# A change to a kernel

A Trainium2 kernel in raw Bass. Each change is traced through the code before it is run; then its result is given, and at the end why.

## The inputs

From the reference program:

~~~python
D_MODEL = 1024
BATCH = 1
SEQ = 512
DEPTH = 2
HEAD_DIM = 64
ROPE_THETA = 10000.0
NORM_EPS = 1e-6
D_FF = 4 * D_MODEL
Q_BLOCK = 128
A_HEADS = D_MODEL // (2 * HEAD_DIM)
IDX_HEADS = 4
DSA_TOPK = 256
B_HEADS = D_MODEL // (2 * HEAD_DIM)
B_KV_GROUPS = 2
CMP_BLOCK = 32
CMP_STRIDE = 16
CMP_HIDDEN = 256
SLC_BLOCK = 64
SLC_TOPN = 16
WINDOW = 512
C_HEADS = D_MODEL // (2 * HEAD_DIM)
EVEN_SPLITS = (A_HEADS * HEAD_DIM, HEAD_DIM, HEAD_DIM, IDX_HEADS * HEAD_DIM, HEAD_DIM, IDX_HEADS, B_HEADS * HEAD_DIM, 6 * B_KV_GROUPS * HEAD_DIM, 3 * B_HEADS)
EVEN_IN = sum(EVEN_SPLITS)
EVEN_MIX = (A_HEADS + B_HEADS) * HEAD_DIM
ODD_MIX = C_HEADS * 2 * HEAD_DIM
ODD_IN = 3 * ODD_MIX
DEPTH_2 = 1
GRID_W = 64
N_META = 16
EPS = 1e-6
NA_HEADS = 8
NA_HEAD_DIM = 64
NA_WIDTH = NA_HEADS * NA_HEAD_DIM
NA_WIN_H = 8
NA_WIN_W = 16
HG_HEADS = 4
HG_DK = 128
HG_DV = 128
HG_KDIM = HG_HEADS * HG_DK
HG_VDIM = HG_HEADS * HG_DV
HG_CHUNK = 16
D_FF_2 = 4 * D_MODEL
IN_COLS = sum(IN_SPLIT)
def setup_inputs(seed=0):
    out = dict(first_inputs(seed))
    for name, value in second_inputs(seed + 1).items():
        if name != "x":
            out[name + "_2"] = value
    return out
def setup_inputs(seed=0):
    import zlib
    import numpy as np
    out = dict(_drawn_inputs(seed))
    spreads = {}
    factors = {'even_cmp_pe': 7.324,
     'odd_lambda': 8.0,
     'hg_norm_2': 3.653,
     'na_rpb_2': 8.0,
     'hg_lb_logits_2': 5.391}
    for name, (base, spread) in spreads.items():
        noise = np.random.default_rng([zlib.crc32(name.encode()), seed]).standard_normal(out[name].shape)
        drawn = base * np.exp(spread * noise) if base else spread * noise
        out[name] = jnp.asarray(drawn.astype(out[name].dtype))
    for name, factor in factors.items():
        out[name] = (out[name] * factor).astype(out[name].dtype)
    return out
~~~

## The kernel

This version passes the check below. Parts that the changes do not touch are left out, as marked.

~~~python
import math
from contextlib import ExitStack
import numpy as np
import concourse.bass as bass
from concourse import mybir
F32 = mybir.dt.float32
BF16 = mybir.dt.bfloat16
U8 = mybir.dt.uint8
R32 = mybir.dt.float32r
ALU = mybir.AluOpType
ACT = mybir.ActivationFunctionType
AX = mybir.AxisListType
T = 512
D = 1024
NT = 4
KT = 8
META = 16
# ... lines 18 to 65 left out
class Signal:
# ... lines 67 to 69 left out
    def next(self, *names):
        self.n += self.by
        for name in names:
            assert Signal.counting or self.n <= self.values[name], name
            if Signal.counting:
                self.values[name] = self.n
        return self.sem, self.by
    def at(self, name):
        return self.sem, 1 if Signal.counting else self.values[name]
    def now(self, back=0):
        return self.sem, max(self.n - back * self.by, 1)
# ... lines 81 to 86 left out
def run(*programs):
    for p in programs:
        for _ in p:
            pass
def beside(main, other, n):
    for _ in main:
        for _ in range(n):
            next(other, None)
        yield
    for _ in other:
        yield
def build(nc, ins, out):
    ctx = ExitStack()
    with ctx:
        def sb(name, shape, dt=F32):
            return ctx.enter_context(nc.sbuf_tensor(name, shape, dt))[tuple(slice(None) for _ in shape)]
# ... lines 103 to 107 left out
        banks = ctx.enter_context(nc.psum_tensor("banks", [128, 8, 512], F32))[:, :, :]
        bank = [banks[:, i, :] for i in range(8)]
        h = sb("h", [128, NT, D])
        rows = sb("rows", [NROWS, 128])
        ident = sb("k_c_ident", [128, 128])
# ... lines 113 to 119 left out
        uMl = sb("uMl", [128, KT, META], R32)
        STG = [sb(f"stg{i}", [128, 2048]) for i in range(2)]
        WH = [sb(f"wh{i}", [128, 2048], R32) for i in range(2)]
        WL = [sb(f"wl{i}", [128, 2048], R32) for i in range(2)]
        ARENA = 17920
        arena_at = nc.sbuf_base
        big = sb("big", [128, ARENA])
        hTr = nc.alloc_sbuf_tensor_at("hTr", [128, 16384], R32, offset=arena_at)[:, :]
        cols = sb("cols", [128, 128])
# ... lines 129 to 136 stand in the diff
        cosT = sb("k_c_cos", [128, T])
        sinT = sb("k_c_sin", [128, T])
        rotm = sb("k_c_rot", [128, 128])
# ... lines 140 to 143 left out
        winm = sb("k_c_win", [128, 64])
        lb = sb("lb", [128, 2, 2, 4])
        xs = [big[:, ARENA - (i + 1) * D:ARENA - i * D] for i in range(NT)]
        def region(at, shape):
            n = int(np.prod(shape[1:]))
            assert at + n <= ARENA, (at, shape)
            v = big[0:shape[0], at:at + n]
            return v.rearrange("p (a b) -> p a b", b=shape[2]) if len(shape) == 3 else v
        def regions(at, *shapes):
            views = []
            for shape in shapes:
                views.append(region(at, shape))
                at += int(np.prod(shape[1:]))
            return views, at
# ... lines 158 to 165 left out
        win_in, zero_in, pad_in = signal("win_in", 16), signal("zero_in", 16), signal("pad_in", 16)
        bias_in = [signal(f"bias_in{i}", 16) for i in range(2)]
        hgain_in, stored = signal("hgain_in", 16), signal("stored", 16)
        p_mm, p_turn, p_rot = signal("p_mm"), signal("p_turn"), signal("p_rot")
        p_score, p_flip, p_out, p_cmp, p_hg = [signal(n) for n in ("p_score", "p_flip", "p_out", "p_cmp", "p_hg")]
        a_hi, a_sq, a_part, a_keep, a_rope = [signal(n) for n in ("a_hi", "a_sq", "a_part", "a_keep", "a_rope")]
        a_up, a_exp, a_flip, a_misc, a_hg = [signal(n) for n in ("a_up", "a_exp", "a_flip", "a_misc", "a_hg")]
        v_lo, v_add, v_part, v_keep, v_rope = [signal(n) for n in ("v_lo", "v_add", "v_part", "v_keep", "v_rope")]
        v_norm, v_up, v_max, v_prob, v_top = [signal(n) for n in ("v_norm", "v_up", "v_max", "v_prob", "v_top")]
        v_misc, v_hg = signal("v_misc"), signal("v_hg")
        g_pow, g_cos, g_up, g_misc, g_hg = [signal(n) for n in ("g_pow", "g_cos", "g_up", "g_misc", "g_hg")]
# ... lines 177 to 185 left out
        def tm_piece(key, name, k0, c0, raw=False):
# ... lines 187 to 191 left out
        for k0 in (0, 4):
# ... lines 193 to 206 left out
        for c in range(2):
            src = ins["even_w_out"][:, c * 512:(c + 1) * 512]
# ... lines 209 to 253 left out
        def take(pe, key):
            kts, ncols, _, raw = SPEC[key]
            if Signal.counting:
                ORDER.append(key)
                if not raw:
                    SPLITS.append(key)
            if raw:
                pe.wait_ge(*piece_in[ORDER.index(key) % 2].at(key))
                return stage_of(key).rearrange("p (k n) -> p k n", n=ncols)
            pe.wait_ge(*v_lo.at(key))
            return [x.rearrange("p (k n) -> p k n", n=ncols) for x in halves_of(key)]
        at_split = {}
        def split(e, key, ahead=1):
# ... lines 267 to 297 left out
        def products(pe, outp, pairs, start, stop):
            n = len(pairs)
            for k, (lh, ll, rh, rl) in enumerate(pairs):
                for m, (x, y) in enumerate(((lh, rh), (lh, rl), (ll, rh))):
                    t = pe.matmul(outp, x, y, start=(start and k == 0 and m == 0), stop=(stop and k == n - 1 and m == 2))
            return t
        def tokens(k, t0, n):
            if t0 == T:
                return uMh[:, k, 0:n], uMl[:, k, 0:n]
            return uTh[:, k, t0:t0 + n], uTl[:, k, t0:t0 + n]
        def fm(pe, outp, w, c0, tag, n0=0, n=T):
            wh, wl = w
            for k in range(KT):
                if tag is not None:
                    pe.wait_ge(*v_part.at((tag, k)))
                t = products(pe, outp, [(wh[:, k, c0:c0 + 128], wl[:, k, c0:c0 + 128], *tokens(k, n0, n))],
                             k == 0, k == KT - 1)
            return t
        def tm(pe, outp, w, t0, part, ncols, k0):
            wh, wl = w
            return products(pe, outp, [(*tokens(k0 + k, t0, part), wh[:, k, 0:ncols], wl[:, k, 0:ncols])
                                       for k in range(4)], k0 == 0, k0 == 4)
# ... lines 320 to 336 left out
        def act_norm(act, tag, gname, g0):
            act.wait_ge(*v_misc.at("cols"))
            for k in range(KT):
                act.wait_ge(*p_turn.at((tag, k)))
                act.activation(uTh[:, k, 0:T], bank[k], ACT.Copy, scale=col(gname, g0 + k)).then_inc(*a_part.next((tag, k)))
            yield
# ... lines 343 to 350 left out
        def dve_norm_twice(dve, tag, gname, g0):
# ... lines 352 to 374 left out
        def pool_norm(pool, tag, twice=False):
            for i in range(NT):
                pool.wait_ge(*v_norm.at((tag, "ms", i)))
                pool.tensor_tensor(nrm[:, i, 5:6], nrm[:, i, 4:5], half[:, 0:1], ALU.pow).then_inc(*g_pow.next((tag, i)))
                if twice:
                    pool.wait_ge(*v_norm.at((tag, "ms2", i)))
                    pool.tensor_tensor(nrm[:, i, 8:9], nrm[:, i, 7:8], half[:, 0:1], ALU.pow).then_inc(
                        *g_pow.next((tag, "2", i)))
            yield
        def pe_add(pe, tag, lhs, nk, ready, free, banks=range(8)):
# ... lines 385 to 400 left out
        def act_add(act, tag, nk, norm=None, gain=False, scratch=None):
# ... lines 402 to 415 left out
        def dve_add(dve, tag, nk, norm=None, gain=False, banks=range(8)):
# ... lines 417 to 494 left out
                def free(pe, c, i):
                    if q < 3:
                        pe.wait_ge(*a_up.at((tag, "relu", q + 1, c * 4 + i)))
                    else:
                        pe.wait_ge(*v_add.at(((tag, "down", 2), c, i)))
# ... lines 500 to 517 left out
        def pool_mlp(pool, tag):
            for q in range(4):
                yield from pool_up(pool, tag, q)
# ... lines 521 to 603 left out
        (qaT, kaT, va, qiT, kiT, qbT, kcT, ksT, vsb, kwT, vcT, vw), at = regions(
            0, [128, 4, T], [128, T], [128, 4, 64], [128, 2, T], [128, T], [128, 4, T], [128, T], [128, T],
            [128, 4, 128], [128, T], [128, T], [128, 4, 128])
# ... lines 607 to 610 left out
        (X_0, X_1, cH, cG, w2s, kcc, vcc), _ = regions(X0, [128, 2, T], [128, 2, T], [128, 4, 62], [128, 4, 62],
                                                      [128, 4, 64], [128, 32], [128, 8, 64])
        X = (X_0, X_1)
# ... lines 614 to 1131 left out
            def free(pe, c, i):
                if c:
                    pe.wait_ge(*v_part.at(("dsa", 3)))
                elif i == 0:
                    pe.wait_ge(*v_rope.at("qa3"))
                else:
                    pe.wait_ge(*a_exp.at(("even", N_UNITS - 1 if i == 3 else N_UNITS - 2, 1)))
            return pe_add(pe, ("out0",), lhs, 8, ready, free, OUT0_BANKS)
        (QT, KTt, V, OQ, lm, lamb, lv, subg, PD0, PD1, PD2, TD0, TD1), _ = regions(
            0, [128, 8, T], [128, 8, T], [128, 4, D], [128, 2, T], [128, 128], [128, 256], [128, 4], [128, 1],
            [128, 528], [128, 528], [128, 528], [128, 528], [128, 528])
# ... lines 1143 to 1223 left out
            dve.tensor_tensor(uMl, meta_y, uMh.bitcast(F32), ALU.subtract).then_inc(*v_part.next("meta"))
# ... lines 1225 to 1308 left out
        def dve_dr(dve):
            for m in range(len(DR) + 1):
# ... lines 1311 to 1313 left out
                if m:
                    name, _, _, dest, _ = DR[m - 1]
# ... lines 1316 to 1350 left out
        def dve_diff_max(dve, n):
            hh, i = DIFF[n]
            for c in range(2):
                dve.wait_ge(*p_score.at(("diff", n, c)))
                dve.tensor_reduce(small[n % 16][:, c:c + 1], diff_bank(n, c)[:, 0:(i + 1) * 128], AX.X, ALU.max,
                                  negate=True).then_inc(*v_max.next(("diff", n, c)))
        def act_diff_exp(act, n):
            hh, i = DIFF[n]
            w, m = (i + 1) * 128, small[n % 16]
            for c in range(2):
# ... lines 1361 to 1366 left out
                act.activation(diff_p(n, c)[:, 0:w], diff_bank(n, c)[:, 0:w], ACT.Exp, bias=m[:, c:c + 1],
                               accum_out=m[:, 2 + c:3 + c]).then_inc(*a_exp.next(("diff", n, c)))
# ... lines 1369 to 1457 left out
        def pe_diff(pe):
            N = len(DIFF)
# ... lines 1460 to 1475 left out
        def act_diff(act):
            N = len(DIFF)
# ... lines 1478 to 1493 left out
        def dve_diff(dve):
            N = len(DIFF)
# ... lines 1496 to 1521 left out
        def pe_out1(pe):
# ... lines 1523 to 1526 left out
            def free(pe, c, i):
                if c:
                    pe.wait_ge(*v_part.at(("rows", 7)))
                elif i < 2:
                    pe.wait_ge(*v_rope.at("dq7"))
# ... lines 1532 to 1542 stand in the diff
            for f in range(4):
                if f % 2 == 0:
                    w = take(pe, ("nq", f // 2))
                t = fm(pe, bank[f % 4], w, f % 2 * 128, "n4" if f == 0 else None)
                t.then_inc(*p_mm.next(("nq", f), *([("free", ("nq", f // 2))] if f % 2 else [])))
                yield
        def dve_nq(dve):
            for f in range(4):
# ... lines 1551 to 1556 stand in the diff
            for f in range(4):
                if f % 2 == 0:
                    split("act", ("nq", f // 2))
                else:
                    act.wait_ge(*p_mm.at(("nq", f)))
                    act.activation(nq[:, f, :], bank[f][:, ::-1], ACT.Copy, scale=0.125).then_inc(*a_keep.next(("nq", f)))
                yield
        def kept(f, name):
            return (a_keep if f % 2 else v_keep).at((name, f))
        def pe_nk(pe):
            for f in range(4):
                if f % 2 == 0:
                    w = take(pe, ("nk", f // 2))
                pe.wait_ge(*kept(f, "nq"))
                fm(pe, bank[f], w, f % 2 * 128, None).then_inc(*p_mm.next(("nk", f)))
                t = fm(pe, bank[4 + f][:, 0:META], w, f % 2 * 128, None, T, META)
                t.then_inc(*p_mm.next(("nk", f, "meta"), *([("free", ("nk", f // 2))] if f % 2 else [])))
                yield
        def dve_nk(dve):
            for f in range(4):
                if f % 2 == 0:
# ... lines 1578 to 1584 stand in the diff
                if f % 2 == 0:
                    split("act", ("nk", f // 2))
# ... lines 1587 to 1635 stand in the diff
            pool.dma_start(pad.rearrange("h a b -> (h a) b"), ins["c_zero"]).then_inc(*zero_in.next("zero"))
            pool.wait_ge(*zero_in.at("zero"))
# ... lines 1638 to 1767 stand in the diff
            sets = []
            for d in range(2):
                views, at = regions(at, *[[128, T if c == 1 or (c == 0 and d) else T + META] for c in range(3)])
                sets.append(views)
            FQK.append(sets)
        assert at <= HG1
# ... lines 1774 to 1777 left out
        def dve_bounds(dve):
            dve.tensor_tensor(lb[:, :, 0, :], lg[:, :, 1, :], lg[:, :, 0, :], ALU.subtract)
            dve.tensor_tensor(lb[:, :, 1, :], lg[:, :, 0, :], lg[:, :, 1, :], ALU.subtract).then_inc(*v_hg.next("lb0"))
            dve.wait_ge(*a_hg.at("lb"))
            dve.tensor_scalar(lb, lb, 1.0, None, ALU.add).then_inc(*v_hg.next("lb1"))
            dve.wait_ge(*v_hg.now())
            dve.reciprocal(lb, lb).then_inc(*v_hg.next("lb"))
            yield
        def act_bounds(act):
# ... lines 1787 to 1854 stand in the diff
        def pe_z_free(pe, hd, x):
            n = 4 * hd + x - 2
            if n < 0:
                pe.wait_ge(*v_hg.at(("hq", 3)))
            elif n % 4 == 3:
                pe.wait_ge(*v_hg.at((n // 4, "diag")))
            else:
                pe.wait_ge(*a_hg.at((n // 4, "k", n % 4)))
        def pe_gates(pe, hd):
            wh, wl = take(pe, ("z", hd))
            for x, (d, c0, n) in enumerate(GATES):
                b = z_bank(hd, x)[:, 0:n]
                pe_z_free(pe, hd, x)
                for k in range(KT):
# ... lines 1869 to 1871 left out
                    if k == KT - 1:
                        t.then_inc(*p_mm.next(("z", hd, x), *([("free", ("z", hd))] if x == 2 else [])))
# ... lines 1874 to 1889 left out
        def act_gates(act, hd):
            split("act", ("z", hd))
            for x, (d, c0, n) in enumerate(GATES):
                F_, Q_, K_ = FQK[hd % 2][d]
# ... lines 1894 to 1913 left out
        def dve_gates(dve, hd):
            split("dve", ("z", hd))
            for x, (d, c0, n) in enumerate(GATES):
                F_, Q_, K_ = FQK[hd % 2][d]
# ... lines 1918 to 1936 left out
        def pool_gates(pool, hd):
            for x in range(3):
# ... lines 1939 to 1943 left out
                if x == 2:
                    F_, Q_, K_ = FQK[hd % 2][0]
# ... lines 1946 to 1958 left out
        def pe_levels(pe, hd):
            for li in range(7):
                for d in range(2):
                    F_, Q_, K_ = FQK[hd % 2][d]
# ... lines 1963 to 1993 left out
        def pool_levels(pool, hd):
            for li in range(7):
                for d in range(2):
# ... lines 1997 to 2002 left out
                    qv = pairs(Q_, T, m)[:, :, qs, :]
# ... lines 2004 to 2132 left out
            dve.tensor_tensor(oh, oh, r.unsqueeze(2).to_broadcast([128, 4, 128]), ALU.mult).then_inc(*v_hg.next((hd, "on")))
# ... lines 2134 to 2253 left out
        def pe_out2(pe):
            def ready(pe, g):
                pe.wait_ge(*v_part.at(("mix", g * 4 + 3)))
            def free(pe, c, i):
                pe.wait_ge(*v_part.at(("mix", 3)))
# ... lines 2259 to 2297 left out
        def pe_program(pe):
            pe.wait_ge(*rows_in.at("rows"))
            pe.wait_ge(*ident_in.at("ident"))
            pe.transpose(bank[7][:, 0:NROWS], rows[:, :], ident[0:NROWS, 0:NROWS]).then_inc(*p_turn.next("cols"))
# ... lines 2302 to 2309 left out
            for x in range(3):
                pe_er(pe, *divmod(2 + x, 3))
            run(pe_compressed(pe), pe_even(pe))
            run(pe_norm(pe, "n1"), pe_mlp(pe, "mlp0", "n1"))
# ... lines 2314 to 2320 stand in the diff
        def act_program(act):
            engine["act"], at_split["act"] = act, 0
            run(act_squares(act, "n0"))
            split("act", ORDER[0], 0)
            run(act_norm(act, "n0", "mix_norm_g", 0), act_rope(act, r_index))
# ... lines 2326 to 2331 left out
            act_er(act, 1)
            run(act_even(act), act_add(act, ("out0",), 8, "n1", False, (P[3], P[4])))
            run(act_norm(act, "n1", "mlp_norm_g", 0), act_mlp(act, "mlp0", "n2"))
# ... lines 2335 to 2342 stand in the diff
            run(act_norm(act, "n5", "norm_mlp_2", 0), act_mlp(act, "mlp2", "final"))
        def dve_program(dve):
            engine["dve"], at_split["dve"] = dve, 0
# ... lines 2346 to 2349 left out
            split("dve", ORDER[0], 0)
# ... lines 2351 to 2353 left out
            split("dve", ("w1", 0, 0))
            run(dve_gate(dve), dve_rope(dve, r_query, dve_query_hook))
            dve_er(dve, 0)
            split("dve", ("w1", 1, 1))
            dve_gelu(dve)
            run(dve_compressed(dve), dve_even(dve), dve_add(dve, ("out0",), 8, "n1", False, OUT0_BANKS))
            run(dve_norm(dve, "n1", "mlp_norm_g", 0), dve_mlp(dve, "mlp0", "n2"))
            run(dve_norm(dve, "n2", "mix_norm_g", 8), dve_meta(dve), dve_values(dve), dve_lambda(dve))
# ... lines 2362 to 2369 stand in the diff
            run(dve_norm(dve, "n5", "norm_mlp_2", 0), dve_mlp(dve, "mlp2", "final"), dve_final(dve))
        def pool_program(pool):
            pool.dma_start(big[:, X0 + 1792:X0 + 1920], ins["c_causal"]).then_inc(*masks_in.next("masks"))
            pool.dma_start(big[:, X0 + 1920:X0 + 2048], ins["c_cmp"]).then_inc(*masks_in.next("masks"))
            pool.wait_ge(*v_misc.at("half"))
            run(pool_norm(pool, "n0"))
            pool.wait_ge(*masks_in.at("masks"))
            pool.wait_ge(*ident_in.at("ident"))
            pool.tensor_copy(causal, big[:, X0 + 1792:X0 + 1920])
            pool.tensor_copy(cmpm, big[:, X0 + 1920:X0 + 2048])
            pool.tensor_copy(identb, ident).then_inc(*g_misc.next("masks"))
            pool.wait_ge(*piece_in[1].at(ORDER[1]))
            pool.dma_start(big[:, X0:X0 + 1792], ins["c_lev"]).then_inc(*lev_in.next("lev"))
            pool.wait_ge(*lev_in.at("lev"))
            pool.tensor_copy(lev, big[:, X0:X0 + 1792]).then_inc(*g_misc.next("lev"))
# ... lines 2385 to 2390 left out
            run(pool_norm(pool, "n1"), pool_mlp(pool, "mlp0"), pool_norm(pool, "n2"), pool_lambda(pool))
            run(pool_meta(pool), pool_diff(pool))
# ... lines 2393 to 2400 stand in the diff
            pool.wait_ge(*p_turn.at(("n5", 7)))
            pool.dma_start(fgain, bass.AP(ins["norm_final_2"].tensor, 0, [[0, 128], [1, D]])).then_inc(*gain_in.next("final"))
            run(pool_mlp(pool, "mlp2"), pool_norm(pool, "final"))
# ... lines 2404 to 2428 left out
def kernel(**inputs):
# ... lines 2430 to 2435 left out
    for n, a in arrays.items():
        ins[n] = nc.dram_tensor(n, a.shape, mybir.dt.from_np(a.dtype), kind="ExternalInput").ap()
# ... lines 2438 to 2448 left out
~~~

## The check

Each version is built for the chip and then run in the instruction-level simulator with its race detector on. The run must end, and the outputs must be finite and agree with the reference within bounds. A version can fail by a data race, a semaphore race, a deadlock, NaN or inf, wrong values, a read of memory that it has not written, or a refusal by the build. The simulator fills memory that was never written with NaN and refuses most reads of bytes that still belong to an earlier tile.

## Change 1, to the kernel above

~~~diff
--- before.py
+++ after.py
@@ -129,8 +129,10 @@
         lev = sb("lev", [128, 14 * 128], U8)
         nrm = sb("nrm", [128, NT, 16])
         small = [sb(f"sm{i}", [128, 16]) for i in range(16)]
-        P = [sb(f"p{i}", [128, 528]) for i in range(5)]
-        TT = [sb(f"t{i}", [128, 528]) for i in range(4)]
+        PP = sb("p", [128, 5, 528])
+        TP = sb("t", [128, 4, 528])
+        P = [PP[:, i, :] for i in range(5)]
+        TT = [TP[:, i, :] for i in range(4)]
         q_at = nc.sbuf_base
         Q = [sb(f"q{i}", [128, D]) for i in range(2)]
         Qr = nc.alloc_sbuf_tensor_at("qr", [128, 2 * D], R32, offset=q_at)[:, :]
@@ -1532,11 +1534,12 @@
                 else:
                     pe.wait_ge(*a_exp.at(("diff", 31, 1)))
             return pe_add(pe, ("out1",), lhs, 8, ready, free, OUT1_BANKS)
-        (nq, nk, nv, nbr), at = regions(0, [128, 4, T], [128, 4, T + META], [128, 4, T], [128, 2, 896])
+        (nq, nk, nv, nbr), at = regions(0, [128, 4, T], [128, 4, T + 2 * META], [128, 4, T], [128, 2, 896])
         HG0 = 2048
         HG1 = max(at, HG0 + 7040)
         (hv, hsg, hq, nvm, hvm, ST, oh), _ = regions(
             HG1, [128, 4, T], [128, 4, T], [128, 4, T], [META, T], [META, T], [128, 8, 128], [128, 4, 128])
+        na_third = region(HG1 + 3 * 4 * T + 2 * T, [128, 2, T + META])
         onT, ohT = nq, hq
         pad = nc.dram_tensor("pad", (8, 15, 128), F32, kind="Internal").ap()
         def pe_nq(pe):
@@ -1551,6 +1554,9 @@
                 if f % 2 == 0:
                     split("dve", ("nq", f // 2))
                     dve.wait_ge(*p_mm.at(("nq", f)))
+                    if f == 0:
+                        dve.memset(nk[:, :, T:T + 2 * META], 0.0).then_inc(*v_keep.next("nk zero"))
+                        dve.wait_ge(*v_keep.now())
                     dve.tensor_scalar(nq[:, f, :], bank[f][:, ::-1], 0.125, None, ALU.mult).then_inc(*v_keep.next(("nq", f)))
                 yield
         def act_nq(act):
@@ -1578,7 +1584,10 @@
                     split("dve", ("nk", f // 2))
                     dve.wait_ge(*p_mm.at(("nk", f, "meta")))
                     dve.tensor_copy(nk[:, f, 0:T], bank[f])
-                    dve.tensor_copy(nk[:, f, T:T + META], bank[4 + f][:, 0:META]).then_inc(*v_keep.next(("nk", f)))
+                    for g in range(2):
+                        s = slice(g * 64, (g + 1) * 64)
+                        t = dve.tensor_copy(nk[s, f, T + g * META:T + (g + 1) * META], bank[4 + f][s, 0:META])
+                    t.then_inc(*v_keep.next(("nk", f)))
                 yield
         def act_nk(act):
             for f in range(4):
@@ -1587,49 +1596,42 @@
                 else:
                     act.wait_ge(*p_mm.at(("nk", f, "meta")))
                     act.activation(nk[:, f, 0:T], bank[f], ACT.Copy)
-                    act.activation(nk[:, f, T:T + META], bank[4 + f][:, 0:META], ACT.Copy).then_inc(*a_keep.next(("nk", f)))
-                yield
-        TOK_BANKS = {"nv": (0, 1, 2, 3, 4), "hv": (5, 6, 7, 0, 1), "hg": (2, 3, 4, 5)}
-        def pe_tok(pe, tag, free):
-            bks = TOK_BANKS[tag]
+                    act.wait_ge(*v_keep.at("nk zero"))
+                    for g in range(2):
+                        s = slice(g * 64, (g + 1) * 64)
+                        t = act.activation(nk[s, f, T + g * META:T + (g + 1) * META], bank[4 + f][s, 0:META], ACT.Copy)
+                    t.then_inc(*a_keep.next(("nk", f)))
+                yield
+        def pe_nv(pe):
             for k0 in (0, 4):
-                w = take(pe, (tag, k0))
-                for i, b in enumerate(bks):
+                w = take(pe, ("nv", k0))
+                for i in range(NT + 1):
+                    part = 128 if i < NT else META
                     if k0 == 0:
-                        free(pe, i)
-                    part = 128 if i < NT else META
-                    t = tm(pe, bank[b][0:part, :], w, i * 128, part, 512, k0)
-                    names = [(tag, i)] if k0 else []
-                    if i == len(bks) - 1:
-                        names.append(("free", (tag, k0)))
+                        pe.wait_ge(*kept(i % 4, "nk"))
+                    t = tm(pe, bank[i][0:part, :], w, i * 128, part, 512, k0)
+                    names = [("nv", i)] if k0 else []
+                    if i == NT:
+                        names.append(("free", ("nv", k0)))
                     if names:
                         t.then_inc(*p_mm.next(*names))
             yield
-        def pe_nv(pe):
-            def free(pe, i):
-                pe.wait_ge(*kept(i if i < 4 else 0, "nk"))
-            return pe_tok(pe, "nv", free)
-        def keep_bank(tag, i):
-            dest, meta = {"nv": (nv, nvm), "hv": (hv, hvm)}[tag]
-            b = bank[TOK_BANKS[tag][i]]
-            return (dest[:, i, :], b) if i < NT else (meta, b[0:META, :])
-        def act_tok(act, tag):
+        def act_nv(act):
             for k0 in (0, 4):
-                split("act", (tag, k0))
+                split("act", ("nv", k0))
             for i in (1, 3):
-                dest, b = keep_bank(tag, i)
-                act.wait_ge(*p_mm.at((tag, i)))
-                act.activation(dest, b, ACT.Copy).then_inc(*a_keep.next((tag, i)))
-            yield
-        def dve_tok(dve, tag):
+                act.wait_ge(*p_mm.at(("nv", i)))
+                act.activation(nv[:, i, :], bank[i], ACT.Copy).then_inc(*a_keep.next(("nv", i)))
+            yield
+        def dve_nv(dve):
             for k0 in (0, 4):
-                split("dve", (tag, k0))
+                split("dve", ("nv", k0))
             for i in (0, 2, 4):
-                dest, b = keep_bank(tag, i)
-                dve.wait_ge(*p_mm.at((tag, i)))
-                dve.tensor_copy(dest, b).then_inc(*v_keep.next((tag, i)))
-            yield
-        NB = [nbr[:, i, :] for i in range(2)]
+                dve.wait_ge(*p_mm.at(("nv", i)))
+                dve.tensor_copy(nv[:, i, :] if i < NT else nvm, bank[i] if i < NT else bank[i][0:META, :]).then_inc(
+                    *v_keep.next(("nv", i)))
+            yield
+        NB = [nbr[:, 0, :], nbr[:, 1, :], Q[1][:, 0:896], big[:, at:at + 896]]
         def pool_pad(pool):
             pool.wait_ge(*p_turn.at(("n4", 7)))
             pool.dma_start(winm, ins["c_win"]).then_inc(*win_in.next("win"))
@@ -1638,130 +1640,217 @@
             pool.dma_start(pad[:, :, 48:79], ins["na_rpb_2"].rearrange("o h a b -> (o h) a b")).then_inc(*pad_in.next("pad"))
             pool.wait_ge(*pad_in.at("pad"))
             yield
-        def pool_bias(pool):
-            for hh in range(8):
-                b = NB[hh % 2]
-                if hh >= 2:
-                    pool.wait_ge(*v_max.at(("na", (hh - 2) * 4 + 3, "s")))
-                for e2 in range(2):
-                    src = bass.AP(pad.tensor, hh * 15 * 128 + e2 * 128, [[1, 64], [128, 14], [1, 64]])
-                    pool.dma_start(b[e2 * 64:(e2 + 1) * 64, :].rearrange("p (a b) -> p a b", b=64), src).then_inc(
-                        *bias_in[hh % 2].next(("bias", hh)))
-                if hh == 0:
-                    pool.wait_ge(*win_in.at("win"))
-                pool.wait_ge(*bias_in[hh % 2].at(("bias", hh)))
-                bv = b.rearrange("p (a b) -> p a b", b=64)
-                pool.tensor_tensor(bv, bv, winm.unsqueeze(1).to_broadcast([128, 14, 64]), ALU.add).then_inc(
-                    *g_misc.next(("bias", hh)))
-                yield
-        NA = [(hh, i) for hh in range(8) for i in range(NT)]
-        def na_p(n):
-            return P[n % 5]
-        def na_rows(hh):
-            return slice((hh % 2) * 64, (hh % 2) * 64 + 64)
+        def pool_bias(pool, hh):
+            b = NB[hh % 4]
+            if hh >= 4:
+                pool.wait_ge(*v_max.at(("na", (hh // 2 - 2) * 4 + 3, "s")))
+            elif hh == 2:
+                pool.wait_ge(*v_norm.at(("n4", 3)))
+            for e2 in range(2):
+                src = bass.AP(pad.tensor, hh * 15 * 128 + e2 * 128, [[1, 64], [128, 14], [1, 64]])
+                pool.dma_start(b[e2 * 64:(e2 + 1) * 64, :].rearrange("p (a b) -> p a b", b=64), src).then_inc(
+                    *bias_in[hh % 2].next(("bias", hh)))
+            if hh == 0:
+                pool.wait_ge(*win_in.at("win"))
+            pool.wait_ge(*bias_in[hh % 2].at(("bias", hh)))
+            bv = b.rearrange("p (a b) -> p a b", b=64)
+            pool.tensor_tensor(bv, bv, winm.unsqueeze(1).to_broadcast([128, 14, 64]), ALU.add).then_inc(
+                *g_misc.next(("bias", hh)))
+        NA = [(f, i) for f in range(4) for i in range(NT)]
+        JOBS = [("hq", f) for f in range(4)] + [("hv", i) for i in range(NT + 1)] + [("hg", i) for i in range(NT)]
+        NA_STEPS = len(NA) + 3
+        JOBS_AT = [[] for _ in range(NA_STEPS)]
+        for x in range(2 * len(JOBS)):
+            JOBS_AT[x * (NA_STEPS - 1) // (2 * len(JOBS))].append(divmod(x, 2))
+        job_w = {}
+        def job_bank(jb):
+            kind, x = JOBS[jb]
+            return bank[6 + jb % 2][0:META, :] if x == NT else bank[6 + jb % 2]
+        def job_kept(jb):
+            return (a_keep if jb % 2 else v_keep).at(("job", jb))
+        def pe_job(pe, jb, hf):
+            kind, x = JOBS[jb]
+            if hf == 0:
+                pe.wait_ge(*(job_kept(jb - 2) if jb >= 2 else kept(2 + jb, "nk")))
+            names = [("job", jb)] if hf else []
+            if kind == "hq":
+                if hf == 0 and x % 2 == 0:
+                    job_w[kind] = take(pe, (kind, x // 2))
+                wh, wl = job_w[kind]
+                s = slice(x % 2 * 128, (x % 2 + 1) * 128)
+                t = products(pe, job_bank(jb), [(wh[:, k, s], wl[:, k, s], *tokens(k, 0, T))
+                                                for k in range(hf * 4, hf * 4 + 4)], hf == 0, hf == 1)
+                if hf and x % 2:
+                    names.append(("free", (kind, x // 2)))
+            else:
+                if x == 0:
+                    job_w[kind, hf] = take(pe, (kind, hf * 4))
+                t = tm(pe, job_bank(jb), job_w[kind, hf], x * 128, 128 if x < NT else META, 512, hf * 4)
+                if jb + 1 == len(JOBS) or JOBS[jb + 1][0] != kind:
+                    names.append(("free", (kind, hf * 4)))
+            if names:
+                t.then_inc(*p_mm.next(*names))
+        def job_dest(jb):
+            kind, x = JOBS[jb]
+            return hvm if x == NT else {"hq": hq, "hv": hv, "hg": hsg}[kind][:, x, :]
+        def act_job(act, jb):
+            if jb % 2:
+                act.wait_ge(*p_mm.at(("job", jb)))
+                act.activation(job_dest(jb), job_bank(jb), ACT.Copy).then_inc(*a_keep.next(("job", jb)))
+        def dve_job(dve, jb):
+            if jb % 2 == 0:
+                dve.wait_ge(*p_mm.at(("job", jb)))
+                dve.tensor_copy(job_dest(jb), job_bank(jb)).then_inc(*v_keep.next(("job", jb)))
+        def jobs_done(n):
+            return [jb for jb, hf in JOBS_AT[n - 1] if hf] if 0 < n <= NA_STEPS else []
+        def split_jobs(name, n):
+            for jb, hf in JOBS_AT[n] if n < NA_STEPS else ():
+                kind, x = JOBS[jb]
+                if kind == "hq" and hf == 0 and x % 2 == 0:
+                    split(name, (kind, x // 2))
+                elif kind != "hq" and x == 0:
+                    split(name, (kind, hf * 4))
+        NP = [PP[:, 0:2, :], PP[:, 2:4, :], na_third]
+        def na_pair(n):
+            return NP[n % 3]
+        def na_turned(n):
+            return TP[:, 2 * (n % 2):2 * (n % 2) + 2, 0:T]
+        def na_meta(n):
+            return P[4][0:META, (n % 2) * 256:(n % 2 + 1) * 256]
+        NA_META = bank[2][:, 0:2 * META]
+        NA_META_T = bank[2][0:META, 256:512]
         def pe_na_scores(pe, n):
-            hh, i = NA[n]
-            p, f = na_rows(hh), hh // 2
-            qv = nq[p, f, T - (i + 1) * 128:T - i * 128]
-            b0, b1 = bank[2 * n % 4], bank[(2 * n + 1) % 4]
+            f, i = NA[n]
             if n == 0:
-                for x in range(4):
+                for x in range(3):
                     pe.wait_ge(*kept(x, "nv"))
-                pe.wait_ge(*v_keep.at(("nv", 4)))
+            else:
+                pe.wait_ge(*v_max.at(("na", n - 1, "s")))
+            qv = [nq[g * 64:(g + 1) * 64, f, T - (i + 1) * 128:T - i * 128] for g in range(2)]
+            for g in range(2):
+                pe.matmul(bank[g], qv[g], nk[g * 64:(g + 1) * 64, f, 0:T], start=True, stop=True)
             if n >= 2:
-                pe.wait_ge(*v_max.at(("na", n - 2, "s")))
-            pe.matmul(b0, qv, nk[p, f, 0:T], start=True, stop=True)
-            pe.matmul(b1[:, 0:META], qv, nk[p, f, T:T + META], start=True, stop=True).then_inc(*p_score.next(("na", n)))
+                pe.wait_ge(*v_misc.at(("na", n - 2)))
+            pe.matmul(NA_META, nq[:, f, T - (i + 1) * 128:T - i * 128], nk[:, f, T:T + 2 * META],
+                      start=True, stop=True).then_inc(*p_score.next(("na", n)))
         def dve_na_max(dve, n):
-            hh, i = NA[n]
-            q, m = na_p(n), small[n % 16]
+            f, i = NA[n]
+            q, m = na_pair(n), small[n % 16]
             o = (6 - 2 * i) * 64
             dve.wait_ge(*p_score.at(("na", n)))
             if i == 0:
-                dve.wait_ge(*g_misc.at(("bias", hh)))
-            if n >= 5:
-                dve.wait_ge(*p_flip.at(("na", n - 5)))
-            dve.tensor_tensor(q[:, 0:T], bank[2 * n % 4], NB[hh % 2][:, o:o + T], ALU.add)
-            dve.tensor_copy(q[:, T:T + META], bank[(2 * n + 1) % 4][:, 0:META]).then_inc(*v_max.next(("na", n, "s")))
+                dve.wait_ge(*g_misc.at(("bias", 2 * f + 1)))
+            if n >= 3:
+                dve.wait_ge(*p_flip.at(("na", n - 3)))
+            for g in range(2):
+                dve.tensor_tensor(q[:, g, 0:T], bank[g], NB[(2 * f + g) % 4][:, o:o + T], ALU.add)
+            dve.tensor_copy(q[:, :, T:T + META], NA_META.rearrange("p (g n) -> p g n", g=2)).then_inc(
+                *v_max.next(("na", n, "s")))
             dve.wait_ge(*v_max.now())
-            dve.tensor_reduce(m[:, 0:1], q, AX.X, ALU.max, negate=True).then_inc(*v_max.next(("na", n)))
+            dve.tensor_reduce(m[:, 0:2], q, AX.X, ALU.max, negate=True).then_inc(*v_max.next(("na", n)))
         def act_na_exp(act, n):
-            q, m = na_p(n), small[n % 16]
+            q, m = na_pair(n), small[n % 16]
             act.wait_ge(*v_max.at(("na", n)))
-            act.activation(q, q, ACT.Exp, bias=m[:, 0:1], accum_out=m[:, 1:2]).then_inc(*a_exp.next(("na", n)))
+            for g in range(2):
+                act.activation(q[:, g, :], q[:, g, :], ACT.Exp, bias=m[:, g:g + 1], accum_out=m[:, 2 + g:3 + g]).then_inc(
+                    *a_exp.next(("na", n, g)))
         def dve_na_prob(dve, n):
-            q, m = na_p(n), small[n % 16]
-            dve.wait_ge(*a_exp.at(("na", n)))
-            dve.reciprocal(m[:, 2:3], m[:, 1:2]).then_inc(*v_prob.next(("na", n, "r")))
+            q, m = na_pair(n), small[n % 16]
+            dve.wait_ge(*a_exp.at(("na", n, 1)))
+            dve.reciprocal(m[:, 4:6], m[:, 2:4]).then_inc(*v_prob.next(("na", n, "r")))
             dve.wait_ge(*v_prob.now())
-            dve.tensor_scalar(q, q, m[:, 2:3], None, ALU.mult).then_inc(*v_prob.next(("na", n)))
+            for g in range(2):
+                t = dve.tensor_scalar(q[:, g, :], q[:, g, :], m[:, 4 + g:5 + g], None, ALU.mult)
+            t.then_inc(*v_prob.next(("na", n)))
         def pe_na_flip(pe, n):
-            q = na_p(n)
+            q = na_pair(n)
             pe.wait_ge(*v_prob.at(("na", n)))
-            if n >= 1:
+            if n:
                 pe.wait_ge(*a_flip.at(("na", n - 1)))
                 pe.wait_ge(*v_misc.at(("na", n - 1)))
-            for k in range(4):
-                pe.transpose(bank[4][:, k * 128:(k + 1) * 128], q[:, k * 128:(k + 1) * 128], ident)
-            pe.transpose(bank[5][0:META, 0:128], q[:, T:T + META], ident).then_inc(*p_flip.next(("na", n)))
+            else:
+                pe.wait_ge(*kept(3, "nv"))
+                pe.wait_ge(*v_keep.at(("nv", 4)))
+            for g in range(2):
+                for k in range(4):
+                    s = slice(k * 128, (k + 1) * 128)
+                    pe.transpose(bank[3 + g][:, s], q[:, g, s], ident)
+            if n + 1 < len(NA):
+                pe.wait_ge(*v_max.at(("na", n + 1, "s")))
+            for g in range(2):
+                t = pe.transpose(NA_META_T[:, g * 128:(g + 1) * 128], q[:, g, T:T + META], ident)
+            t.then_inc(*p_flip.next(("na", n)))
         def act_na_flip(act, n):
             act.wait_ge(*p_flip.at(("na", n)))
             if n >= 2:
                 act.wait_ge(*p_out.at(("na", n - 2)))
-            act.activation(TT[2 * n % 4][:, 0:T], bank[4], ACT.Copy).then_inc(*a_flip.next(("na", n)))
+            act.activation(na_turned(n), banks[:, 3:5, :], ACT.Copy).then_inc(*a_flip.next(("na", n)))
         def dve_na_flip(dve, n):
             dve.wait_ge(*p_flip.at(("na", n)))
             if n >= 2:
                 dve.wait_ge(*p_out.at(("na", n - 2)))
-            dve.tensor_copy(TT[(2 * n + 1) % 4][0:META, 0:128], bank[5][0:META, 0:128]).then_inc(*v_misc.next(("na", n)))
+            dve.tensor_copy(na_meta(n), NA_META_T).then_inc(*v_misc.next(("na", n)))
         def pe_na_out(pe, n):
-            hh, i = NA[n]
-            f = hh // 2
-            o = bank[6 + f % 2][na_rows(hh), T - (i + 1) * 128:T - i * 128]
+            f, i = NA[n]
             pe.wait_ge(*a_flip.at(("na", n)))
             pe.wait_ge(*v_misc.at(("na", n)))
-            if f >= 2 and n % 8 == 0:
-                pe.wait_ge(*a_keep.at(("on", f - 2)))
+            if i == 0:
+                pe.wait_ge(*(a_keep.at(("on", f - 1)) if f else kept(1, "nk")))
+            o = [bank[5][g * 64:(g + 1) * 64, T - (i + 1) * 128:T - i * 128] for g in range(2)]
             for k in range(4):
-                pe.matmul(o, nv[:, k, hh * 64:hh * 64 + 64], TT[2 * n % 4][:, k * 128:(k + 1) * 128],
-                          start=(k == 0), stop=False)
-            t = pe.matmul(o, nvm[:, hh * 64:hh * 64 + 64], TT[(2 * n + 1) % 4][0:META, 0:128], start=False, stop=True)
+                for g in range(2):
+                    hh = 2 * f + g
+                    pe.matmul(o[g], nv[:, k, hh * 64:hh * 64 + 64], na_turned(n)[:, g, k * 128:(k + 1) * 128],
+                              start=(k == 0), stop=False)
+            for g in range(2):
+                hh = 2 * f + g
+                t = pe.matmul(o[g], nvm[:, hh * 64:hh * 64 + 64], na_meta(n)[:, g * 128:(g + 1) * 128], start=False, stop=True)
             t.then_inc(*p_out.next(("na", n)))
         def act_na_out(act, n):
-            hh, i = NA[n]
-            if n % 8 == 7:
-                f = hh // 2
+            f, i = NA[n]
+            if i == 3:
                 act.wait_ge(*p_out.at(("na", n)))
-                act.activation(onT[:, f, :], bank[6 + f % 2][:, ::-1], ACT.Copy).then_inc(*a_keep.next(("on", f)))
+                act.activation(onT[:, f, :], bank[5][:, ::-1], ACT.Copy).then_inc(*a_keep.next(("on", f)))
         def pe_na(pe):
             N = len(NA)
-            for n in range(N + 6):
-                if n >= 6:
-                    pe_na_out(pe, n - 6)
-                if 0 <= n - 4 < N:
-                    pe_na_flip(pe, n - 4)
+            for n in range(NA_STEPS):
+                jobs = list(JOBS_AT[n])
+                if jobs:
+                    pe_job(pe, *jobs.pop(0))
+                if n >= 3:
+                    pe_na_out(pe, n - 3)
+                for jb, hf in jobs:
+                    pe_job(pe, jb, hf)
+                if 0 <= n - 2 < N:
+                    pe_na_flip(pe, n - 2)
                 if n < N:
                     pe_na_scores(pe, n)
                 yield
         def act_na(act):
             N = len(NA)
-            for n in range(N + 6):
-                if n >= 6:
-                    act_na_out(act, n - 6)
-                if 0 <= n - 4 < N:
-                    act_na_flip(act, n - 4)
+            for n in range(NA_STEPS + 1):
+                for jb in jobs_done(n):
+                    act_job(act, jb)
                 if 0 <= n - 1 < N:
                     act_na_exp(act, n - 1)
+                if 0 <= n - 3 < N:
+                    act_na_out(act, n - 3)
+                if 0 <= n - 2 < N:
+                    act_na_flip(act, n - 2)
+                split_jobs("act", n)
                 yield
         def dve_na(dve):
             N = len(NA)
-            for n in range(N + 6):
-                if 0 <= n - 4 < N:
-                    dve_na_flip(dve, n - 4)
-                if 0 <= n - 3 < N:
-                    dve_na_prob(dve, n - 3)
+            for n in range(NA_STEPS + 1):
+                if 0 <= n - 2 < N:
+                    dve_na_prob(dve, n - 2)
                 if 0 <= n - 1 < N:
                     dve_na_max(dve, n - 1)
+                for jb in jobs_done(n):
+                    dve_job(dve, jb)
+                if 0 <= n - 2 < N:
+                    dve_na_flip(dve, n - 2)
+                split_jobs("dve", n)
                 yield
         FQK, at = [], HG0
         for s in range(2):
@@ -1787,68 +1876,39 @@
             act.wait_ge(*v_hg.at("lb0"))
             act.activation(lb, lb, ACT.Exp).then_inc(*a_hg.next("lb"))
             yield
-        def pe_hv(pe):
-            def free(pe, i):
-                if i == 0:
-                    pe.wait_ge(*a_keep.at(("on", 3)))
-            return pe_tok(pe, "hv", free)
-        def pe_hg(pe):
-            return pe_tok(pe, "hg", lambda pe, i: pe.wait_ge(*v_keep.at(("hv", 0))) if i == 3 else None)
         hgain = Q[0][:, 0:T]
         def pool_gain(pool):
             pool.wait_ge(*a_hg.at("lb"))
             pool.dma_start(hgain, bass.AP(ins["hg_norm_2"].tensor, 0, [[0, 128], [1, T]])).then_inc(*hgain_in.next("hgain"))
             yield
+        def act_silu(act):
+            for f in range(4):
+                act.wait_ge(*job_kept(f))
+                act.wait_ge(*p_flip.at(("na", 15)))
+                act.activation(P[f][:, 0:T], hq[:, f, :], ACT.Sigmoid).then_inc(*a_hg.next(("hq", f)))
+            yield
+        def dve_silu(dve):
+            for f in range(4):
+                dve.wait_ge(*a_hg.at(("hq", f)))
+                dve.tensor_tensor(hq[:, f, :], P[f][:, 0:T], hq[:, f, :], ALU.mult).then_inc(*v_hg.next(("hq", f)))
+            yield
         def act_gain(act):
-            for k0 in (0, 4):
-                split("act", ("hg", k0))
             for i in range(NT):
-                act.wait_ge(*p_mm.at(("hg", i)))
-                act.activation(P[i][:, 0:T], bank[TOK_BANKS["hg"][i]], ACT.Sigmoid).then_inc(*a_hg.next(("hg", i)))
+                act.wait_ge(*job_kept(9 + i))
+                act.wait_ge(*p_out.at(("na", 15)))
+                act.activation(TT[i][:, 0:T], hsg[:, i, :], ACT.Sigmoid).then_inc(*a_hg.next(("hg", i)))
             yield
         def dve_gain(dve):
-            for k0 in (0, 4):
-                split("dve", ("hg", k0))
             for i in range(NT):
                 dve.wait_ge(*a_hg.at(("hg", i)))
-                dve.tensor_tensor(P[i][:, 0:T], P[i][:, 0:T], bank[TOK_BANKS["hg"][i]], ALU.mult).then_inc(
-                    *v_hg.next(("silu", i)))
+                dve.tensor_tensor(hsg[:, i, :], TT[i][:, 0:T], hsg[:, i, :], ALU.mult).then_inc(*v_hg.next(("silu", i)))
             yield
         def pool_silu_gain(pool):
             pool.wait_ge(*hgain_in.at("hgain"))
             for i in range(NT):
                 pool.wait_ge(*v_hg.at(("silu", i)))
-                pool.tensor_tensor(hsg[:, i, :], P[i][:, 0:T], hgain, ALU.mult).then_inc(*g_hg.next(("hsg", i)))
-            yield
-        HQ_P = (4, 0, 1, 2)
-        def pe_hq(pe):
-            for f in range(4):
-                if f % 2 == 0:
-                    w = take(pe, ("hq", f // 2))
-                if f == 0:
-                    pe.wait_ge(*kept(3, "hv"))
-                    pe.wait_ge(*v_keep.at(("hv", 4)))
-                if f == 2:
-                    pe.wait_ge(*v_hg.at(("silu", 1)))
-                t = fm(pe, bank[f], w, f % 2 * 128, None)
-                t.then_inc(*p_mm.next(("hq", f), *([("free", ("hq", f // 2))] if f % 2 else [])))
-                yield
-        def act_hq(act):
-            for f in range(4):
-                if f % 2 == 0:
-                    split("act", ("hq", f // 2))
-                act.wait_ge(*p_mm.at(("hq", f)))
-                if f:
-                    act.wait_ge(*g_hg.at(("hsg", f - 1)))
-                act.activation(P[HQ_P[f]][:, 0:T], bank[f], ACT.Sigmoid).then_inc(*a_hg.next(("hq", f)))
-                yield
-        def dve_hq(dve):
-            for f in range(4):
-                if f % 2 == 0:
-                    split("dve", ("hq", f // 2))
-                dve.wait_ge(*a_hg.at(("hq", f)))
-                dve.tensor_tensor(hq[:, f, :], P[HQ_P[f]][:, 0:T], bank[f], ALU.mult).then_inc(*v_hg.next(("hq", f)))
-                yield
+                pool.tensor_tensor(hsg[:, i, :], hsg[:, i, :], hgain, ALU.mult).then_inc(*g_hg.next(("hsg", i)))
+            yield
         GATES = ((0, 0, T), (0, T, META), (1, 0, T))
         def z_bank(hd, x):
             return bank[(4 * hd + x) % 2]
@@ -2314,7 +2374,6 @@
             run(pe_norm(pe, "n2"), pe_values(pe), pe_meta_columns(pe), pe_diff(pe))
             run(pe_norm(pe, "n3"), pe_mlp(pe, "mlp1", "n3"))
             run(pe_norm(pe, "n4"), pe_nq(pe), pe_nk(pe), pe_nv(pe), pe_na(pe))
-            run(pe_hv(pe), pe_hg(pe), pe_hq(pe))
             run(heads_of(lambda hd: pe_gates(pe, hd), lambda hd: pe_levels(pe, hd), lambda hd: pe_rest(pe, hd)))
             run(beside(pe_mixing(pe, 0), pe_rest(pe, 3), 2), pe_mixing(pe, 1), pe_out2(pe))
             run(pe_norm(pe, "n5"), pe_mlp(pe, "mlp2", "n5"))
@@ -2335,8 +2394,8 @@
             run(act_norm(act, "n2", "mix_norm_g", 8), act_meta(act), act_values(act), act_lambda(act), act_meta_columns(act))
             run(act_diff(act), act_add(act, ("out1",), 8, "n3"))
             run(act_norm(act, "n3", "mlp_norm_g", 8), act_mlp(act, "mlp1", "n4", True))
-            run(act_norm(act, "n4", "norm_mix_2", 0), act_nq(act), act_nk(act), act_tok(act, "nv"), act_na(act))
-            run(act_bounds(act), act_tok(act, "hv"), act_gain(act), act_hq(act))
+            run(act_norm(act, "n4", "norm_mix_2", 0), act_nq(act), act_nk(act), act_nv(act), act_bounds(act), act_na(act))
+            run(act_silu(act), act_gain(act))
             run(heads_of(lambda hd: act_gates(act, hd), lambda hd: iter(range(14)), lambda hd: act_rest(act, hd)))
             run(beside(act_mixing(act, 0), act_rest(act, 3), 2), act_mixing(act, 1), act_mixed(act))
             run(act_add(act, ("out2",), 8, "n5"))
@@ -2362,8 +2421,8 @@
             run(dve_meta_columns(dve), dve_meta_rest(dve))
             run(dve_diff(dve), dve_add(dve, ("out1",), 8, "n3", False, OUT1_BANKS))
             run(dve_norm(dve, "n3", "mlp_norm_g", 8), dve_mlp(dve, "mlp1", "n4", True))
-            run(dve_norm_twice(dve, "n4", "norm_mix_2", 0), dve_nq(dve), dve_nk(dve), dve_tok(dve, "nv"), dve_na(dve))
-            run(dve_bounds(dve), dve_tok(dve, "hv"), dve_gain(dve), dve_hq(dve))
+            run(dve_norm_twice(dve, "n4", "norm_mix_2", 0), dve_nq(dve), dve_nk(dve), dve_nv(dve), dve_bounds(dve), dve_na(dve))
+            run(dve_silu(dve), dve_gain(dve))
             run(heads_of(lambda hd: dve_gates(dve, hd), lambda hd: dve_levels(dve, hd), lambda hd: dve_rest(dve, hd)))
             run(beside(dve_mixing(dve, 0), dve_rest(dve, 3), 2), dve_mixing(dve, 1), dve_mixed(dve))
             run(dve_add(dve, ("out2",), 8, "n5"))
@@ -2393,8 +2452,12 @@
             run(pool_norm(pool, "n3"))
             pool.wait_ge(*p_turn.at(("n3", 7)))
             pool.dma_start(fgain, bass.AP(ins["final_norm_g"].tensor, 0, [[0, 128], [1, D]])).then_inc(*gain_in.next("fg"))
-            run(pool_mlp(pool, "mlp1"), pool_norm(pool, "n4", True), pool_pad(pool), pool_bias(pool))
-            run(pool_gain(pool), pool_silu_gain(pool))
+            run(pool_mlp(pool, "mlp1"), pool_norm(pool, "n4", True), pool_pad(pool))
+            for hh in range(8):
+                pool_bias(pool, hh)
+                if hh == 1:
+                    run(pool_gain(pool))
+            run(pool_silu_gain(pool))
             run(heads_of(lambda hd: pool_gates(pool, hd), lambda hd: pool_levels(pool, hd), lambda hd: pool_rest(pool, hd)))
             run(pool_rest(pool, 3), pool_mixing(pool))
             run(pool_norm(pool, "n5"))
~~~

### Trace

1. Hunks in order.
 - `P`/`TT` become views of `PP` [128,5,528] and `TP` [128,4,528].
 - `nk` widens to T+32 columns; `na_third` is added in the arena.
 - `dve_nq` zeroes the `nk` tail and signals `v_keep` "nk zero"; `dve_nk`/`act_nk` write the meta keys per 64-partition half.
 - `pe_tok`/`act_tok`/`dve_tok` become `nv`-only. `NB` grows to 4 buffers (adding `Q[1]` and `big[:, at:at+896]`).
 - `pool_bias` becomes a plain function per head.
 - The `hq`, `hv`, `hg` projections become `JOBS` run inside the `na` loop on banks 6 and 7.
 - `na` handles head pairs: scores in banks 0, 1, 2; turns in 3, 4 and 2; output in 5.
 - silu/gain read SBUF; the programs are reordered.

2. Arena sums, in columns. `nq` 2048, `nk` 4·544=2176, `nv` 2048, `nbr` 1792, so `at`=8064 and HG1=max(8064, 9088)=9088. `NB[3]` covers 8064..8960, below HG1. `hv` is 9088, `hsg` 11136, `hq` 13184, `nvm` 15232, `hvm` 15744, `ST` 16256. `na_third` starts at 9088+6144+1024=16256 and ends at 17312, on `ST` and the first 32 columns of `oh`, not on `nvm`/`hvm`. FQK ends at 2048+2·3120=8288, within `assert at <= HG1`. `P` and `TT` keep their element counts. Closed for space.

3. Does the zero half of `nk` reach the merged meta matmul? The memset precedes `v_keep.next("nk zero")`, DVE waits `v_keep.now()`, and ACT waits `v_keep.at("nk zero")`. Head g writes partitions g·64.. at column T+g·16; the other half stays 0. The K=128 product therefore gives two separate 16-column blocks. Closed.

4. Are the `na` banks guarded? Banks 0..2 start after `kept(x, "nv")` for x<3; banks 3 and 4 after `kept(3, "nv")` and `("nv", 4)`; bank 5 after `kept(1, "nk")`, whose meta was in 4+1. Bank 2 holds scores and turned meta. The turn waits `v_max.at(("na", n + 1, "s"))`, so the newer scores have been read; the next scores wait `v_misc.at(("na", n - 2))`. In bank 5 the two open groups lie on partitions 0-63 and 64-127. The Trainium skill's PSUM page makes zero regions per bank × quadrant, so neither `start` clears the other's bits. Closed.

5. Rotations. `na_pair` n%3 is rewritten after `p_flip` of n-3. `na_turned` n%2 waits `p_out` of n-2. Bias buffers hh%4: hh=4 waits ("na",3,"s"), the last reader of hh=0 and 1; hh=6 waits ("na",7,"s"). `Q[1]` is guarded by `v_norm.at(("n4", 3))`; the exact last use of `Q[1]` is left out. `tensor_tensor` takes one PSUM input, which is legal on VectorE.

6. Job banks: `bank[6 + jb % 2]`. Jobs 0 and 1 wait `kept(2, "nk")` and `kept(3, "nk")`, which used banks 6 and 7; later jobs wait `job_kept(jb - 2)`, same parity and bank. Closed.

7. Schedule by hand. There are 13 jobs and 26 halves; NA_STEPS=16+3=19; step = x·18//26.
 - hq0: 0,0. hq1: 1,2. hq2: 2,3. hq3: 4,4.
 - hv0: x=8 in step 5, x=9 in step 6.
 - hv1: 6,7. hv2: 8,9. hv3: 9,10. hv4 (meta rows): x=16 and x=17, both in step 11.
 - hg0: 12,13. The last is x=25 in step 17.
 Weight takes: ("hq",0) step 0, ("hq",1) step 2, ("hv",0) step 5, ("hv",4) step 6, ("hg",0) step 12, ("hg",4) step 13. The "free" increments: ("hq",0) at x=3, step 2; ("hq",1) at x=7, step 4; ("hv",0) and ("hv",4) only at x=16 and 17, step 11, because `JOBS[jb + 1][0] != kind` first holds for the last `hv` job.

8. How many split weights can live at once? `WH` and `WL` have two buffers of 2048 columns. One `hv` piece is 4·512=2048, one `hq` piece 8·256=2048. From step 6 to step 11 both buffers hold `hv`, since `job_w[kind, hf]` keeps both halves for all five row tiles. In the passing code `pe_tok` finished all tiles with one half and signalled ("free", (tag, 0)) before the second half.

9. Who splits the next piece, and when? `split(e, key, ahead=1)` has its body left out. The printed calls are `split("act", ORDER[0], 0)` as a start, then one call per key with the default, which reads as splitting the piece after `key`. Both readings are tested.

10. Reading ahead=0, split `key` itself. PE step 2 has jobs x=3 and x=4; x=4 does `take(pe, ("hq", 1))`, waiting `v_lo.at(key)`, before `pe_na_flip(pe, 0)`. DVE step 2 runs `dve_na_flip(dve, 0)`, waiting `p_flip.at(("na", 0))`, before `split_jobs("dve", 2)`. PE waits for the split and DVE waits for the flip: a cycle at step 2.

11. Reading ahead=1, split the next piece.
 - Step 0, call for ("hq",0): splits ("hq",1) into the buffer that ("nv",4) left. It passes.
 - Step 2, call for ("hq",1): splits ("hv",0), needing the free of ("hq",0), PE x=3, issued first in step 2. It passes, and PE step 5 finds ("hv",0) ready.
 - Step 5, call for ("hv",0): splits ("hv",4), needing ("hq",1), freed in step 4. It passes.
 - Step 6, call for ("hv",4): splits ("hg",0) into the buffer of ("hv",0), freed at PE step 11.
 ACT and DVE would stop at the end of their step 6.

12. Can PE go from step 6 to step 11 without them? PE step 7 begins with job 5's second half (x=11). `pe_na_out(4)` needs `a_flip` and `v_misc` of 4, both issued in step 6 before the split. Then `pe_na_flip(5)` waits `v_prob.at(("na", 5))`, issued by `dve_na_prob(dve, 5)` in DVE step 7, behind the blocked split. PE stops in step 7, x=16 is never issued, and ("free", ("hv", 0)) never comes. The cycle closes: PE → DVE split → PE.

13. Could the split not wait for the free? Then it would overwrite `WH`/`WL` that jobs 6 to 8 still read. The printed "free" names exist for that wait, so blocking is the likelier behaviour. A raw path is excluded, because `tm` unpacks `wh, wl = w`.

14. Remaining places. `pool_gain` waits `a_hg` "lb", which `act_bounds` now gives before `act_na`. `act_silu` waits `p_flip` 15 before writing `P`; `act_gain` waits `p_out` 15 before writing `TT`; `hsg` is then rewritten in place under `a_hg`/`v_hg` waits. The removed `pe_hv`/`pe_hg`/`pe_hq` waits have no user left in the printed lines; `v_hg` ("hq",3) still has a producer for `pe_z_free`. No fault there.

15. Weighing: bank, arena and rotation checks close, apart from the unseen last use of `Q[1]`. Both readings of `split` leave PE, ACT and DVE waiting on each other inside `na`, at step 2 or around steps 6 and 7, whatever the timing. The remaining doubt is the unseen `split` body, which could race instead of wait. The forecast is a deadlock.

Verdict before the run: it deadlocks (chance of passing: 8 in 100).

### Result

The version deadlocked.

~~~text
DeadlockException: Deadlock detected!
simulate(): machine quiescent with 14 timeline(s) still parked — deadlock:
  Core 0: PE waits for DVE, DVE waits for ACT, ACT waits for PE.
  Core 0: PE is stuck at I-11182 (EventSemaphore, just before kernel.py:1777): v_prob (Sem150) is 222 and must be >= 224. DVE I-17087 (Reciprocal, kernel.py:1760) would add 1, but comes 1 instruction after I-17085, where DVE is stuck; 21 more instructions would add to it.
  Core 0: DVE is stuck at I-17085 (TensorTensor, kernel.py:286): a_hi (Sem132) is 104 and must be >= 105. ACT I-3061 (Activation, kernel.py:282) would add 1, but ACT is stuck at it; 49 more instructions would add to it.
  Core 0: ACT is stuck at I-3061 (Activation, kernel.py:282): p_mm (Sem124) is 239 and must be >= 242. PE I-11254 (Matmult, kernel.py:304) would add 1, but comes 62 instructions after I-11182, where PE is stuck;
~~~

## Trying a fix

Steps 11 and 12 found it. PE at `v_prob` 222 of 224 is `pe_na_flip(5)`; ACT at `p_mm` 239 of 242 awaits ("free", ("hv", 0)), three increments past job 5: jobs 6, 7, then x=16. DVE awaits `a_hi`. Call ("hv", 4) must move there; ("hg", 4) repeats the slip, step 13 against 16.

~~~diff
--- before.py
+++ after.py
@@ -1709,6 +1709,9 @@
                 if kind == "hq" and hf == 0 and x % 2 == 0:
                     split(name, (kind, x // 2))
-                elif kind != "hq" and x == 0:
-                    split(name, (kind, hf * 4))
+                elif kind != "hq" and hf == 0:
+                    if x == 0:
+                        split(name, (kind, 0))
+                    if jb + 1 == len(JOBS) or JOBS[jb + 1][0] != kind:
+                        split(name, (kind, 4))
         NP = [PP[:, 0:2, :], PP[:, 2:4, :], na_third]
         def na_pair(n):
~~~

The ("hv", 4) call moves to step 11, where PE issues x=16 first with its inputs ready from step 10; ("hg", 0) is then ready for step 12. The ("hg", 4) call moves to step 16 beside x=24. Key order stays the same and no buffer is added. The risk is a fault hidden so far: reuse of `TT`, `Q[1]`, `ST` or the `lb` inputs in left-out lines. That weighs moderately against a sound schedule. Chance of passing: 69 in 100.

The patched version passed the check.

The run confirms that both late `split` calls end the wait cycle and that nothing hidden behind it fails the check; the patched version was not run on a chip. The patch cures the fault, keeps the jobs inside `na`, and gives up only the early issue of those calls, whose buffers were still in use. No run tested the ("hg", 4) move alone. That each call splits one piece ahead is a reading of the left-out `split` body, which the message supports.

## Why change 1 failed

The deciding rule comes from the code's waits and the message: an engine may block for a buffer's release only where the releasing engine, to reach that release, needs nothing that the blocked one issues later, directly or through other engines. In the passing code `pe_tok` ran all row tiles with one half and signalled its free before taking the second, and PE needed nothing behind the blocked split to get there. A chip would hang too: the Trainium skill's hang page names unsatisfiable semaphore waits as a cause.

The trace in hindsight. The forecast was right. Step 12, built on step 11's second reading, decided it, and both hold. Steps 9 to 13 rested on the left-out `split` body; the result selects the one-ahead reading with a wait for the free and discards step 10's reading. Step 5's open use of `Q[1]` is kept by the patched version, so the simulator found no race there. The trace stopped at ("hv", 4) and did not name the same slip at ("hg", 4), which the try moved as well.

To carry over. When weight pieces are prefetched inside a software-pipelined loop, find the step that frees the buffer each prefetch needs, and check that no engine must get past the prefetch for the loop to reach that step.
